# A change to a kernel

A Trainium2 kernel in raw Bass. Each change is traced through the code before it is run; then its result is given, and at the end why.

## The inputs

From the reference program:

~~~python
D_MODEL = 1024
BATCH = 1
SEQ = 512
DEPTH = 1
HEAD_DIM = 64
ATTN_GROUPS = ((128, 1), (512, 4), (2048, 16))
ATTN_HEADS_PER_GROUP = 4
ATTN_HEADS = ATTN_HEADS_PER_GROUP * len(ATTN_GROUPS)
ATTN_WIDTH = ATTN_HEADS * HEAD_DIM
ATTN_OUT_WIDTH = ATTN_HEADS_PER_GROUP * HEAD_DIM
ATTN_BLOCK = 128
ROPE_THETA = 500000.0
ROPE_DIM = HEAD_DIM // 4
RWKV_HEADS = D_MODEL // HEAD_DIM
RWKV_WIDTH = RWKV_HEADS * HEAD_DIM
DECAY_LORA = 64
ICLR_LORA = 64
GATE_LORA = 128
D_FF = 4 * D_MODEL
NORM_EPS = 1e-6
GN_EPS = 64e-5
NEG_INF = -1e30
SPLITS = (ATTN_WIDTH, ATTN_WIDTH, ATTN_WIDTH,
          RWKV_WIDTH, RWKV_WIDTH, RWKV_WIDTH,
          DECAY_LORA, ICLR_LORA, GATE_LORA,
          D_MODEL, D_MODEL)
ATTN_QKV_WIDTH = 3 * ATTN_WIDTH
SHIFT_WIDTH = 3 * RWKV_WIDTH + DECAY_LORA + ICLR_LORA + GATE_LORA
IN_WIDTH = sum(SPLITS)
DEPTH_2 = 2
PLE_DIM = 256
Q_BLOCK = 128
EPS = 1e-6
MLA_HEADS = 8
MLA_Q_RANK = 256
MLA_KV_RANK = 128
MLA_NOPE = 64
MLA_ROPE = 32
def setup_inputs(seed=0):
    out = dict(first_inputs(seed))
    for name, value in second_inputs(seed + 1).items():
        if name != "x":
            out[name + "_2"] = value
    return out
def setup_inputs(seed=0):
    import zlib
    import numpy as np
    out = dict(_drawn_inputs(seed))
    spreads = {}
    factors = {'norm_ffn_pre': 3.283,
     'iclr_a0': 5.085,
     'gn_w': 3.936,
     'gn_b': 5.45,
     'g_q_lora_2': 8.0,
     'g_kv_lora_2': 6.906,
     'g_mla_q_2': 8.0,
     'g_mla_k_2': 8.0,
     'g_diff_q_2': 4.142,
     'g_diff_k_2': 4.327,
     'lam_q1_2': 3.19,
     'lam_q2_2': 8.0,
     'lam_k2_2': 4.911,
     'g_win_q_2': 8.0,
     'g_win_k_2': 8.0,
     'conv_b_2': 4.649,
     'g_ple_in_2': 5.987}
    for name, (base, spread) in spreads.items():
        noise = np.random.default_rng([zlib.crc32(name.encode()), seed]).standard_normal(out[name].shape)
        drawn = base * np.exp(spread * noise) if base else spread * noise
        out[name] = jnp.asarray(drawn.astype(out[name].dtype))
    for name, factor in factors.items():
        out[name] = (out[name] * factor).astype(out[name].dtype)
    return out
~~~

## The kernel

This version passes the check below. Parts that the changes do not touch are left out, as marked.

~~~python
from contextlib import ExitStack
import numpy as np
import concourse.bass as bass
from concourse import mybir
F32 = mybir.dt.float32
F32R = mybir.dt.float32r
I32 = mybir.dt.int32
ALU = mybir.AluOpType
ACT = mybir.ActivationFunctionType
AX = mybir.AxisListType.X
P = 128
T = 512
NQ = T // P
# ... lines 14 to 20 left out
AH, HD = 12, 64
# ... lines 22 to 29 left out
MH, NOPE, ROPE, MV = 8, 64, 32, 64
MQ = NOPE + ROPE
# ... lines 32 to 56 left out
def weight_plan():
# ... lines 58 to 61 left out
    def four(tag, tiles, k=KD, row=0):
# ... lines 63 to 112 left out
    for l in range(LAYERS):
# ... lines 114 to 126 left out
                plan.append(("uk", [tile_of("w_ukv_2", l, 0, (h + i) * P, cols=NOPE, at_col=i * NOPE) for i in range(2)]))
            for h in range(4 * half, 4 * half + 4):
                for t in range(2):
                    plan.append(("uq", [tile_of("w_uq_2", l, t * P, h * MQ, cols=MQ)]))
# ... lines 131 to 147 left out
        for t in range(KD):
            for n in range(4):
                plan.append(("dv", [tile_of("w_in_2", l, t * P, c0 + 1024 + n * P)]))
        gate(1, G_DIFF[0], KD - G_DIFF[0])
        branch(1)
        for n in range(4):
            for t in range(KD):
                plan.append(("sqk", [tile_of("w_in_2", l, t * P, c0 + 1536 + (n + 4 * m) * HD, cols=HD, at_col=m * HD)
# ... lines 156 to 184 left out
    while len(plan) % (RAW * TILES):
        plan.append(("pad", []))
    return plan
def param_columns():
    at, n = {}, 0
    for name, cols in [("c", 8), ("ada_b", 48), ("norm_mix_pre", 8), ("norm_mix_post", 8), ("norm_ffn_pre", 8),
# ... lines 191 to 193 left out
        n += cols
    for name, cols in [("g_mix_2", 8), ("g_q_lora_2", 2), ("g_kv_lora_2", 1), ("g_mla_q_2", 1), ("g_mla_k_2", 1),
# ... lines 196 to 198 left out
        for l in range(LAYERS):
            at[name, l] = n
            n += cols
# ... lines 202 to 257 left out
class Signals:
    def __init__(self, nc, ctx):
        self.nc, self.ctx, self.of = nc, ctx, {}
    def __getitem__(self, name):
        if name not in self.of:
            self.of[name] = self.ctx.enter_context(self.nc.semaphore(name))
        return self.of[name]
class Counts:
    def __init__(self, eng, sem, step):
        self.eng, self.sem, self.last = eng, sem, step
# ... lines 268 to 272 left out
    def up(self, name):
        self.raised[name] = self.raised.get(name, 0) + 1
        self.last = name
        return 1
    def own(self):
        return self.value(self.last, self.raised[self.last])
    def due(self, name, n=1):
        self.seen[name] = self.seen.get(name, 0) + n
        return self.value(name, self.seen[name])
# ... lines 282 to 295 left out
        for now, was in zip((self.counts.raised, self.counts.seen), self.start):
            for name in now:
                d = now[name] - was.get(name, 0)
                assert d == self.per.get(name, 0), (name, d)
                now[name] += (self.n - 1) * d
def heads_of_first_block(i, h):
    return [(h, max(i - 1, 0), M_NEAR + 256 - (min(i, 1) + 1) * P),
            (GH + h, 0, M_MOD4 + (3 - i) * P),
            (2 * GH + h, 0, M_MOD16 + (3 - i) * P)]
class Buffers:
# ... lines 306 to 312 stand in the diff
        self.x = sb("x", [P, KD, T])
        self.h_hi, self.h_lo = sb("h_hi", [P, KD, T], F32R), sb("h_lo", [P, KD, T], F32R)
        with nc.sbuf_tensor("plain", [P, 2 * KD + 8, T], F32) as plain:
            self.plain = plain
        split = sb("split", [P, 2 * KD + 8, T], F32R)
        self.o_hi, self.o_lo = split[:, 0:KD], split[:, KD:2 * KD]
        self.s_hi, self.s_lo = split[:, 2 * KD:2 * KD + 4], split[:, 2 * KD + 4:]
        self.const = sb("const", [P, C_END])
        self.par = sb("par", [P, ncols])
# ... lines 322 to 327 left out
        self.psum = {"a": ctx.enter_context(nc.psum_tensor("psum_a", [P, BANKS, T], F32)),
                     "d": ctx.enter_context(nc.psum_tensor("psum_d", [P, BANKS, T], F32))}
        c = self.const
        self.ident, self.ones = c[:, C_IDENT:C_IDENT + P], c[:, C_ONES:C_ONES + P]
# ... lines 332 to 370 left out
        self.L_M, self.L_Q, self.L_K = art(0, 8), art(8, 4), art(12, 4)
# ... lines 372 to 377 left out
        self.L_KRQ, self.L_ROWS = self.plain[:, 2 * KD + 3], (art(2, 2), self.L_E6[:, 0:2])
# ... lines 379 to 383 left out
        self.L_HQ, self.L_VT = art(24, 8), ar(30)
# ... lines 385 to 389 left out
    def ar(self, at, n=1, width=None):
        w = width if width is not None else n * T
# ... lines 392 to 394 left out
    def pc(self, name, k=0, l=None):
        at = (self.cols[name] if l is None else self.cols[name, l]) + k
        return self.par[:, at:at + 1]
    def pcs(self, name, n, l=None):
        at = self.cols[name] if l is None else self.cols[name, l]
        return self.par[:, at:at + n]
def gate_bank(b, l, n):
    return b.psum["d"][:, (b.first_gate[l] + n) % BANKS]
# ... lines 403 to 409 left out
        self.ring, self.n, self.ps, self.full, self.free = ring, n, ps, full, free
# ... lines 411 to 460 left out
        pe.eng.matmul(dst, wh, lo(t), start=False, stop=False)
        m = pe.eng.matmul(dst, wl, hi(t), start=False, stop=t == k - 1)
    return m
def pe_features(pe, ring, tag, act, k=KD, ready=None):
    tl = pe.tile(ring)
    pe.eng.wait_ge(tl.free, pe.emptied(tl))
    pe_product(pe, tl.ps, tag, *act, k, ready).then_inc(tl.full, pe.up("full_" + ring))
    return tl
def pe_four(pe, ring, tag, act, ready, k=KD, between=None):
    tiles = [pe.tile(ring) for _ in range(4)]
# ... lines 471 to 474 left out
        for tl in tiles:
# ... lines 476 to 488 left out
def pe_tokens(pe, ring, tag, n, act, k=KD, between=None):
    tiles = [pe.tile(ring) for _ in range(NQ)]
    pe.eng.wait_ge(tiles[-1].free, pe.emptied(tiles[-1]))
    for t in range(k):
# ... lines 493 to 497 left out
        for q in range(NQ):
# ... lines 499 to 505 left out
            if t == k - 1:
                m.then_inc(tiles[q].full, pe.up("full_" + ring))
    return tiles[-1]
def pe_plain(pe, ring, lhsT, rhs):
    tl = pe.tile(ring)
# ... lines 511 to 515 left out
    tl = pe.tile("a")
# ... lines 517 to 520 left out
def pe_spread(pe, cols, w, rows, ring="d"):
    tl = pe.tile(ring)
# ... lines 523 to 529 left out
def pe_unused(pe, n):
    n0 = pe.opened["a"]
    pe.eng.wait_ge(pe.sem["free_a"], pe.value("full_a", n0 + 1))
    for _ in range(n):
# ... lines 534 to 543 left out
def pe_norm_direct(pe, N):
    b, tiles = pe.b, [pe.tile("a") for _ in range(NQ)]
    pe.eng.wait_ge(tiles[-1].free, pe.emptied(tiles[-1]))
    after = pe.b.psum["d"][:, pe.opened["d"] % BANKS, 0:2 * P]
    pe.eng.wait_ge(pe.sem["free_d"], pe.value("full_d", pe.opened["d"] + 1))
    for t in range(KD):
        for _ in range(UNUSED[3]):
            pe.eng.matmul(after, b.ident, b.const[:, C_MASK4:C_MASK4 + 2 * P], start=True, stop=True)
        pe.eng.wait_ge(pe.sem["sq_direct"], pe.due("sq_direct"))
        for q, tl in enumerate(tiles):
# ... lines 554 to 559 left out
    tl = pe.tile("d")
# ... lines 561 to 574 left out
    tl = pe.tile("a")
# ... lines 576 to 581 left out
    for _ in range(n):
# ... lines 583 to 586 left out
def pe_gate_halves(pe, n):
    b = pe.b
    for _ in range(n):
        half, at = pe.gate_half, pe.at
        pe.gate_half = 1 - half
        cols = slice(half * T // 2, (half + 1) * T // 2)
        tl = pe.tile("a")
# ... lines 594 to 607 left out
    n_units, turned, tl = len(units), {}, None
# ... lines 609 to 655 left out
    tl = pe.tile("d")
# ... lines 657 to 690 left out
def step_of(n0, m, old, both, new, row, v, out, whole, pt, sink=None):
# ... lines 692 to 774 left out
def of(hi, lo, at=0):
    return (lambda t: hi[:, at + t, :]), (lambda t: lo[:, at + t, :])
# ... lines 777 to 782 left out
    tl = pe.tile("d")
# ... lines 784 to 792 left out
    b, tl = pe.b, pe.tile("d")
# ... lines 794 to 803 left out
def pe_rwkv_keys(pe, j):
    b = pe.b
    tiles = [pe.tile("a") for _ in range(2)]
    pe.eng.wait_ge(tiles[1].free, pe.emptied(tiles[1]))
# ... lines 808 to 810 left out
    for n, (w, x) in enumerate(((wh, b.s_hi), (wh, b.s_lo), (wl, b.s_hi))):
        for tl, r in zip(tiles, ROWS):
# ... lines 813 to 817 left out
class PePieces:
# ... lines 819 to 821 left out
    def part(self, n):
# ... lines 823 to 825 left out
        m = pe_product(pe, self.tile.ps, self.tag, *of(b.h_hi, b.h_lo), KD, None, part=range(self.t, self.t + n))
# ... lines 827 to 838 left out
ROWS = (slice(0, HD), slice(HD, P))
def block(t):
    return lambda v, row, out: t[ROWS[row], 2 * v + out]
def pe_units(pe, ring, *terms, width=HD):
    tiles = [pe.tile(ring) for _ in range(2)]
    pe.eng.wait_ge(tiles[1].free, pe.emptied(tiles[1]))
    for v in range(4):
        for k, (lhsT, rhs) in enumerate(terms):
            for n, (row, out) in enumerate(((0, 0), (1, 1), (0, 1), (1, 0))):
                m = pe.eng.matmul(tiles[row].ps[ROWS[out], v * width:(v + 1) * width], lhsT(v, row, out), rhs(v, row, out),
                                  start=k == 0, stop=k == len(terms) - 1)
                if k == len(terms) - 1 and v == 3 and n >= 2:
                    m.then_inc(tiles[row].full, pe.up("full_" + ring))
    return tiles[1]
def pe_own_rows(pe, ring, lhsT, rhs, chunks):
    tl = pe.tile(ring)
    pe.eng.wait_ge(tl.free, pe.emptied(tl))
    for c in chunks:
        for r in ROWS:
# ... lines 858 to 860 left out
class PeChain:
# ... lines 862 to 864 left out
    def inputs(self):
        pe, b = self.pe, self.b
        for tl in (self.turned, self.inverse, self.values):
            pe.eng.wait_ge(tl.free, pe.taken(tl))
        self.solved = pe_units(pe, "a", (block(b.R_TT), lambda v, row, out: b.R_AM[ROWS[row], 2 * v + out]), width=P)
    def maps(self):
# ... lines 871 to 873 left out
        pe_units(pe, "d", (G, lambda v, row, out: b.R_BL[ROWS[row], 2 * v + out]), width=P)
# ... lines 875 to 878 left out
    def step(self, c):
        pe, b = self.pe, self.b
        pe.eng.wait_ge(self.state.free, pe.taken(self.state))
        tl = self.state = pe.tile("d")
        pe.eng.wait_ge(tl.free, pe.emptied(tl))
        for r in ROWS:
# ... lines 885 to 891 left out
def pe_rwkv(pe, j, chain):
    b = pe.b
    H, AR = of(b.h_hi, b.h_lo), b.R_AR[j % 2]
# ... lines 895 to 897 left out
    pe_features(pe, "a", "g2", of(b.s_hi, b.s_lo, 1), 1)
# ... lines 899 to 905 left out
    pe_features(pe, "d", "branch", of(b.s_hi, b.s_lo, 2), 2)
# ... lines 907 to 938 left out
    for src in (b.R_V, b.R_BH, b.R_KH):
        turned = pe_turned(pe, [src[:, q * P:(q + 1) * P] for q in range(NQ)])
    pe_units(pe, "d", (B, R))
    maps = pe_units(pe, "d", (K, lambda v, row, out: AR[ROWS[row], 2 * v + out]), width=P)
    pe_own_rows(pe, "a", lambda r, c: AR[r, c, 0], lambda r, c: b.ident[r, r], range(8))
    pe.eng.wait_ge(normal.free, pe.taken(normal))
    inverse = pe_turned(pe, [b.R_TN[:, 2 * v:2 * v + 2].rearrange("p u t -> p (u t)") for v in range(4)])
    pe.eng.wait_ge(turned.free, pe.taken(turned))
    pe.eng.wait_ge(maps.free, pe.taken(maps))
    values = pe_units(pe, "a", (block(b.R_KA[:, :, 0]), block(b.R_VN)))
# ... lines 949 to 961 stand in the diff
    m.then_inc(tl.full, pe.up("full_a"))
def pe_head_spread(pe, rows, n, width):
    pe.eng.wait_ge(pe.sem["head_inv"], pe.due("head_inv"))
    tiles = [pe.tile("d") for _ in range(n)]
    pe.eng.wait_ge(tiles[-1].free, pe.emptied(tiles[-1]))
    for g, tl in enumerate(tiles):
        part = slice(32 * g, 32 * g + 32)
        pe.eng.matmul(tl.ps[0:width], pe.b.spread[part, 0:width], rows[part], start=True, stop=True)\
            .then_inc(tl.full, pe.up("full_d"))
def pe_heads(pe, tag, n, v_tag, v_n, spread_at, gates):
    b, H = pe.b, of(pe.b.h_hi, pe.b.h_lo)
    which = b.pair[:, HD - 16:HD + 16]
    for k in range(4):
        q_last = pe_features(pe, "a", tag, H)
    if n == 1:
        k_last = pe_features(pe, "a", tag, H)
    for k in range(n - 1):
        pe_features(pe, "a", tag, H)
    pe_head_sums(pe, q_last, which, [b.L_HQ[:, t] for t in range(4)])
    if n > 1:
        k_last = pe_features(pe, "a", tag, H)
    if v_n == 1:
        v = pe_features(pe, "a", v_tag, H)
        pe_head_spread(pe, b.L_ROWS[1][:, 0], 4, P)
        pe_head_sums(pe, k_last, which, [b.L_HQ[:, 4 + t] for t in range(n)])
        pe_gate(pe, gates)
        pe_head_spread(pe, b.L_ROWS[1][:, 1], n, P)
# ... lines 989 to 994 left out
    pe_head_spread(pe, b.L_ROWS[1][:, 0], 4, P)
    pe_head_sums(pe, k_last, which, [b.L_HQ[:, 4 + t] for t in range(n)])
    v = pe_tokens(pe, "a", v_tag, v_n, H, between={spread_at: lambda: pe_head_spread(pe, b.L_ROWS[1][:, 1], n, P)})
    pe.eng.wait_ge(pe.sem["heads_ready"], pe.due("heads_ready", 2))
    pe.eng.wait_ge(v.free, pe.taken(v))
def pe_mla_inputs(pe):
    b = pe.b
    c = pe_four(pe, "a", "c", of(b.h_hi, b.h_lo), "act_lo")
# ... lines 1003 to 1005 left out
    tl = pe.tile("a")
    pe.eng.wait_ge(tl.free, pe.emptied(tl))
    for g, tiles in enumerate(((0, 1), (2,))):
        for q in range(NQ):
            for i, t in enumerate(tiles):
                m = pe.eng.matmul(tl.ps[:, NQ * g + q:NQ * g + q + 1], b.L_CQ[:, t, q * P:(q + 1) * P], b.ones[:, 0:1],
                                  start=i == 0, stop=i == len(tiles) - 1)
    m.then_inc(tl.full, pe.up("full_a"))
    pe_gate(pe)
    pe.eng.wait_ge(pe.sem["norm_inv"], pe.due("norm_inv"))
    for g in range(2):
        pe_spread(pe, b.col[:, 8 + NQ * g:8 + NQ * (g + 1)], 1, P)
    pe_gate(pe)
    pe.eng.wait_ge(pe.sem["act_lo"], pe.due("act_lo", 3))
def pe_mla_heads(pe, half):
# ... lines 1021 to 1030 stand in the diff
        pe_plain(pe, "d", b.const[0:MQ, C_PERM2:C_PERM2 + MQ], b.L_Q[0:MQ, n])
    turned_queries(0)
    turned_queries(1)
    pe_head_sums(pe, tiles[3], ones, [b.L_HQ[0:MQ, n] for n in range(4)])
    pe_gate_halves(pe, G_MLA[0])
    pe_head_spread(pe, rows[:, 1], 4, MQ)
    turned_queries(2)
    turned_queries(3)
    pe_gate_halves(pe, G_MLA[0])
    pe.eng.wait_ge(pe.sem["query_std"], pe.due("query_std"))
    tl = pe.tile("d")
# ... lines 1042 to 1047 left out
def pe_branch(pe):
    b = pe.b
    for n in range(KD):
        pe_features(pe, "d", "branch2", of(b.o_hi, b.o_lo), BW // P, ready="act_lo" if n == 0 else None)
# ... lines 1052 to 1057 left out
def pe_layer(pe, l):
    b = pe.b
    H = of(b.h_hi, b.h_lo)
# ... lines 1061 to 1065 left out
    for half in range(2):
        pe_mla_heads(pe, half)
        if half == 0:
            pe.eng.wait_ge(pe.sem["lam_parts"], pe.due("lam_parts"))
            pe_plain(pe, "a", b.ones[0:HD], b.col[0:HD, 152:154])
# ... lines 1071 to 1083 left out
    for n in range(4, KD):
        pe_features(pe, "d", "out2", H)
    def ple(n):
        for _ in range(n):
            pe_features(pe, "a", "ple", of(b.s_hi, b.s_lo), 2)
    pe.eng.wait_ge(pe.sem["act_lo"], pe.due("act_lo", 2))
# ... lines 1090 to 1094 left out
    def up(n_hidden):
        for n in range(2 * n_hidden):
            pe_features(pe, "a", "gate_up", H)
    def down(half, n_hidden):
        pe.eng.wait_ge(pe.sem["hid_lo"], pe.due("hid_lo", n_hidden))
        for n in range(KD):
            pe_features(pe, "d", "down2", of(b.o_hi, b.o_lo, G2 * half), n_hidden)
# ... lines 1102 to 1112 left out
    last = len(hidden_group(NG2 - 1))
# ... lines 1114 to 1116 left out
    b.first_gate.append(pe.opened["d"])
    pe_four(pe, "d", "pgate", H, "act_lo", between={5: lambda: pe_norm_sums(pe, b.N1), 7: lambda: pe_norm_spread(pe, "a")})
    for n in range(4, KD):
        pe_features(pe, "d", "pgate", H)
def pe_program(eng, sig, b, plan):
    pe = Pe(eng, sig, b, plan)
    H, O = of(b.h_hi, b.h_lo), of(b.o_hi, b.o_lo)
    pe.eng.wait_ge(pe.sem["c_silu"], pe.due("c_silu"))
    tl = pe.tile("d")
# ... lines 1126 to 1139 left out
    for n in range(4, 12):
        raws.append(pe_features(pe, "a", "qk", H))
# ... lines 1142 to 1155 left out
    for n in range(2):
        pe_features(pe, "a", "lora", H)
    pe_features(pe, "a", "rkv", H)
    pe.eng.wait_ge(pe.sem["act_lo"], pe.due("act_lo", 4))
    pe_rwkv_keys(pe, 0)
    pe_features(pe, "a", "rkv", H)
    pe_rwkv_length(pe)
    pe_features(pe, "a", "rkv", H)
# ... lines 1164 to 1166 left out
    pe_features(pe, "a", "gate", H)
    chain.inputs()
    pe_features(pe, "a", "gate", H)
    chain.maps()
    for first in (1, 4):
        tl = pe.tile("a")
# ... lines 1173 to 1179 left out
    tl = pe.tile("a")
# ... lines 1181 to 1186 left out
    for n in range(4, KD):
        pe_features(pe, "d", "branch", O)
# ... lines 1189 to 1193 left out
    def up():
        for n in range(4):
            pe_features(pe, "a", "up1", H)
# ... lines 1197 to 1215 left out
class Act(Counts):
    def __init__(self, eng, sem, b):
        super().__init__(eng, sem, "act_step")
# ... lines 1219 to 1223 left out
def act_square(a, N, k, t, src, src_ready=None):
# ... lines 1225 to 1230 left out
    a.eng.activation(N.sq[:, t % 2], src(t), ACT.Square).then_inc(a.sem["sq"], a.up("sq"))
    if t == k - 1:
        a.counts["sq_used"] = base + max(0, k - 2)
def act_squares(a, N, k, src, src_ready=None):
    for t in range(k):
        act_square(a, N, k, t, src, src_ready)
def act_norm_direct(a, N, src, width, dst, bias=None):
    b, base = a.b, a.counts.get("sq_read", 0)
    for t in range(KD):
# ... lines 1240 to 1243 left out
        a.eng.activation(N.sq[:, t % 2], src(t), ACT.Square).then_inc(a.sem["sq_direct"], a.up("sq_direct"))
# ... lines 1245 to 1249 left out
    a.eng.activation(b.col[:, 176:180], b.psum["a"][:, :, 0], ACT.Sqrt, bias=b.eps, scale=1.0 / width)\
        .then_inc(a.sem["act_step"], a.up("act_step"))
    a.eng.wait_ge(a.sem[a.last], a.own())
    a.eng.sem_inc(a.sem["std"], a.up("std"))
    for q in range(NQ):
        a.eng.sem_inc(a.sem["free_a"], a.up("free_a"))
    act_scaled(a, N, range(KD), dst, bias)
def act_root(a, width):
    a.eng.wait_ge(a.sem["full_a"], a.due("full_a"))
    a.eng.activation(a.b.col[:, 176:180], a.bank()[:, 0:NQ], ACT.Sqrt, bias=a.b.eps, scale=1.0 / width)\
        .then_inc(a.sem["free_a"], a.up("free_a"))
    a.eng.wait_ge(a.sem[a.last], a.own())
    a.eng.sem_inc(a.sem["std"], a.up("std"))
def act_norm(a, N, k, src, width, dst=None, bias=None, src_ready=None):
# ... lines 1264 to 1267 left out
def act_scaled(a, N, ts, dst, bias=None):
    for t in ts:
        a.eng.wait_ge(a.sem["scaled"], a.due("scaled"))
        if bias is None:
            a.eng.activation(dst(t), N.tmp[:, t % 4], ACT.Copy).then_inc(a.sem["act_hi"], a.up("act_hi"))
# ... lines 1273 to 1275 left out
def act_rwkv_copy(a, n):
# ... lines 1277 to 1280 left out
    a.eng.activation(a.b.R_U[:, n % 2, 1:], a.bank(), ACT.Copy).then_inc(a.sem["free_a"], a.up("free_a"))
    a.eng.wait_ge(a.sem[a.last], a.own())
    a.eng.sem_inc(a.sem["u_ready"], a.up("u_ready"))
def act_rwkv_keys(a, j):
# ... lines 1285 to 1289 left out
    a.eng.activation(b.R_SW, a.bank(), ACT.Sigmoid, bias=b.pc("decay_w0", j))\
        .then_inc(a.sem["free_a"], a.up("free_a"))
    a.eng.wait_ge(a.sem["full_a"], a.due("full_a"))
    a.eng.wait_ge(a.sem[a.last], a.own())
    a.eng.activation(b.R_AA, a.bank(), ACT.Sigmoid, bias=b.pc("iclr_a0", j)).then_inc(a.sem["free_a"], a.up("free_a"))
    a.eng.wait_ge(a.sem[a.last], a.own())
    a.eng.sem_inc(a.sem["wa_ready"], a.up("wa_ready"))
def act_rwkv_decays(a):
# ... lines 1298 to 1301 left out
    a.eng.activation(b.R_PB[:, :, 1:], chunks(b.R_CUM), ACT.Exp, scale=-DECAY).then_inc(a.sem["act_step"], a.up("act_step"))
    a.eng.wait_ge(a.sem[a.last], a.own())
    a.eng.activation(b.R_CUM, b.R_CUM, ACT.Exp, scale=DECAY).then_inc(a.sem["decays"], a.up("decays"))
def act_rwkv_squares(a, j):
# ... lines 1306 to 1308 left out
    a.eng.activation(b.R_KK, b.R_K, ACT.Square, scale=b.pc("k_k", j)).then_inc(a.sem["kk_sq"], a.up("kk_sq"))
def act_rwkv_length(a):
# ... lines 1311 to 1313 left out
    a.eng.activation(b.R_SW, a.bank(), ACT.Sqrt).then_inc(a.sem["free_a"], a.up("free_a"))
    a.eng.wait_ge(a.sem[a.last], a.own())
    a.eng.sem_inc(a.sem["kk_std"], a.up("kk_std"))
def act_first_gate(a, dst):
    a.eng.wait_ge(a.sem["full_a"], a.due("full_a"))
    a.eng.wait_ge(a.sem[a.last], a.own())
    a.eng.activation(dst, a.bank(), ACT.Sigmoid).then_inc(a.sem["free_a"], a.up("free_a"))
    a.eng.wait_ge(a.sem[a.last], a.own())
    a.eng.sem_inc(a.sem["gate_ready"], a.up("gate_ready"))
def act_rwkv_taken(a, dst, width=T):
    a.eng.wait_ge(a.sem["full_a"], a.due("full_a"))
    a.eng.wait_ge(a.sem[a.last], a.own())
    a.eng.activation(dst, a.bank()[:, 0:width].rearrange("p (u t) -> p u t", t=dst.shape[-1]), ACT.Copy)\
        .then_inc(a.sem["free_a"], a.up("free_a"))
# ... lines 1328 to 1335 left out
def act_rwkv(a, j):
# ... lines 1337 to 1340 left out
    a.eng.activation(b.R_G[j % 3], a.bank(), ACT.Copy).then_inc(a.sem["free_a"], a.up("free_a"))
# ... lines 1342 to 1369 left out
def act_late_gate(a, n):
    a.eng.wait_ge(a.sem["full_a"], a.due("full_a"))
    a.eng.wait_ge(a.sem[a.last], a.own())
    a.eng.activation(a.b.G_SG[n], a.bank(), ACT.Sigmoid).then_inc(a.sem["free_a"], a.up("free_a"))
    a.eng.wait_ge(a.sem[a.last], a.own())
    a.eng.sem_inc(a.sem["late_gate"], a.up("late_gate"))
def act_rwkv_centered(a):
# ... lines 1377 to 1379 left out
    a.eng.activation(b.R_SQ, b.R_YC, ACT.Square).then_inc(a.sem["yc_sq"], a.up("yc_sq"))
def act_rwkv_deviation(a):
# ... lines 1382 to 1384 left out
    a.eng.activation(b.R_STD, a.bank(), ACT.Sqrt, bias=b.gn_eps, scale=1.0 / HD)\
        .then_inc(a.sem["free_a"], a.up("free_a"))
    a.eng.wait_ge(a.sem[a.last], a.own())
    a.eng.sem_inc(a.sem["gn_std"], a.up("gn_std"))
def act_rwkv_high(a, j):
# ... lines 1390 to 1392 left out
    a.eng.activation(b.o_hi[:, j], b.R_O[:, j], ACT.Copy).then_inc(a.sem["act_hi"], a.up("act_hi"))
# ... lines 1394 to 1411 left out
def act_gate(a, n=1):
    b = a.b
    for _ in range(n):
# ... lines 1415 to 1418 left out
        a.eng.activation(b.L_GATE[a.gate], a.bank(), ACT.Copy).then_inc(a.sem["free_a"], a.up("free_a"))
        a.gate += 1
def act_gate_halves(a, n):
    b = a.b
    for _ in range(n):
        cols = slice(a.gate_half * T // 2, (a.gate_half + 1) * T // 2)
        a.eng.wait_ge(a.sem["full_a"], a.due("full_a"))
        a.eng.wait_ge(a.sem[a.last], a.own())
        a.eng.activation(b.L_GATE[a.gate][:, cols], a.bank()[:, cols], ACT.Copy).then_inc(a.sem["free_a"], a.up("free_a"))
# ... lines 1428 to 1435 left out
def act_rows(a, steps, high, gates=None, hold=False):
    b, pairs = a.b, [st.rows[2 * q:2 * q + 2] for st in steps for q in range(2)]
    for p in range(len(pairs) + 4):
        if 0 <= p - 1 < len(pairs):
            for u in pairs[p - 1]:
                a.eng.wait_ge(a.sem["s_ready"], a.due("s_ready"))
                a.eng.wait_ge(a.sem[a.last], a.own())
                a.eng.activation(u.x, u.x, ACT.Exp, bias=u.neg, scale=1.0 if u.scale is None else u.scale, accum_out=u.sum)\
                    .then_inc(a.sem["e_done"], a.up("e_done"))
            st = steps[(p - 1) // 2]
            if st.sink is not None and p % 2 == 0:
# ... lines 1447 to 1449 left out
        if 0 <= p - 2 < len(pairs):
            for u in pairs[p - 2]:
                for k, dst in u.pt:
                    a.eng.wait_ge(a.sem["full_a"], a.due("full_a"))
                    a.eng.wait_ge(a.sem[a.last], a.own())
                    a.eng.activation(dst, a.bank()[:, 0:dst.shape[1] * P].rearrange("p (k t) -> p k t", t=P), ACT.Copy)\
                        .then_inc(a.sem["free_a"], a.up("free_a"))
        if gates:
            gates(p)
        for f in range(len(steps) // 2):
# ... lines 1460 to 1464 left out
            a.eng.activation(high(f), steps[2 * f].whole, ACT.Copy).then_inc(a.sem["act_hi"], a.up("act_hi"))
def act_attention(a, units, lag=2, gates=0):
    n_units = len(units)
    for s in range(n_units + lag + 1):
        if 0 <= s - 1 < n_units:
            u = units[s - 1]
            a.eng.wait_ge(a.sem["s_ready"], a.due("s_ready"))
            if u.sink is not None:
                a.eng.wait_ge(a.sem[a.last], a.own())
                a.eng.activation(u.sunk, u.sink, ACT.Exp, bias=u.neg).then_inc(a.sem["act_step"], a.up("act_step"))
            a.eng.wait_ge(a.sem[a.last], a.own())
            a.eng.activation(u.e, u.s, ACT.Exp, bias=u.neg, scale=1.0 if u.scale is None else u.scale, accum_out=u.sum)\
                .then_inc(a.sem["e_done"], a.up("e_done"))
        act_gate_halves(a, s % 2 * halves_at(s // 2, n_units // 2, gates))
        if 0 <= s - lag < n_units and units[s - lag].v:
            u = units[s - lag]
            for b0 in range(0, len(u.v), 4):
# ... lines 1482 to 1484 left out
                a.eng.activation(u.pt[:, b0 * P:b0 * P + w], a.bank()[:, 0:w], ACT.Copy)\
                    .then_inc(a.sem["free_a"], a.up("free_a"))
# ... lines 1487 to 1491 left out
def act_output_square(a, u):
    a.eng.wait_ge(a.sem["o_written"], a.due("o_written"))
    a.eng.wait_ge(a.sem[a.last], a.own())
    a.eng.activation(u.square[0], u.o, ACT.Square, accum_out=u.square[1]).then_inc(a.sem["act_step"], a.up("act_step"))
def act_head_root(a, dst, rows, width, name):
    a.eng.wait_ge(a.sem["full_a"], a.due("full_a"))
    a.eng.wait_ge(a.sem[a.last], a.own())
    a.eng.activation(dst[0:rows], a.bank()[0:rows], ACT.Sqrt, bias=a.b.eps[0:rows], scale=1.0 / width)\
        .then_inc(a.sem["free_a"], a.up("free_a"))
    a.eng.wait_ge(a.sem[a.last], a.own())
    a.eng.sem_inc(a.sem[name], a.up(name))
def act_heads(a, n, v_width, gates):
    b = a.b
    for t in range(4):
        act_twice(a, b.L_Q[:, t], b.L_HQ[:, t], P)
    if n == 1:
        act_twice(a, b.L_K[:, 0], b.L_HQ[:, 4], P)
    for t in range(n - 1):
        act_twice(a, b.L_K[:, t], b.L_HQ[:, 4 + t], P)
    act_head_root(a, b.L_ROWS[1][:, 0], P, HD, "head_std")
    if n > 1:
        act_twice(a, b.L_K[:, n - 1], b.L_HQ[:, 3 + n], P)
    if v_width == P:
        a.eng.wait_ge(a.sem["full_a"], a.due("full_a"))
        a.eng.wait_ge(a.sem[a.last], a.own())
        a.eng.activation(b.L_VT, a.bank(), ACT.Copy).then_inc(a.sem["free_a"], a.up("free_a"))
        act_head_root(a, b.L_ROWS[1][:, 1], 32 * n, HD, "head_std")
# ... lines 1519 to 1521 left out
        a.eng.activation(b.L_V[:, :, 0:P], a.bank().rearrange("p (q n) -> p q n", q=NQ), ACT.Copy)\
            .then_inc(a.sem["free_a"], a.up("free_a"))
        return
    act_gate(a, gates)
    act_head_root(a, b.L_ROWS[1][:, 1], 32 * n, HD, "head_std")
    for q in range(NQ):
        a.eng.wait_ge(a.sem["full_a"], a.due("full_a"))
        a.eng.wait_ge(a.sem[a.last], a.own())
        a.eng.activation(b.L_V[:, q, 0:v_width], a.bank()[:, 0:v_width], ACT.Copy)\
            .then_inc(a.sem["free_a"], a.up("free_a"))
def act_twice(a, dst, sq, rows, gain=None):
    a.eng.wait_ge(a.sem["full_a"], a.due("full_a"))
    ps = a.bank()
    a.eng.wait_ge(a.sem[a.last], a.own())
    a.eng.activation(dst[0:rows], ps[0:rows], ACT.Identity, scale=1.0 if gain is None else gain[0:rows])\
        .then_inc(a.sem["act_step"], a.up("act_step"))
    a.eng.wait_ge(a.sem[a.last], a.own())
    a.eng.activation(sq[0:rows], ps[0:rows], ACT.Square).then_inc(a.sem["free_a"], a.up("free_a"))
def act_mla_inputs(a, l):
# ... lines 1541 to 1543 left out
    act_twice(a, b.L_KR, b.L_KRQ, P, b.pc("g_mla_k_2", 0, l))
    act_gate(a)
    a.eng.wait_ge(a.sem["full_a"], a.due("full_a"))
    ps = a.bank()
    for g, width in enumerate((QR, KVR)):
        name = "free_a" if g else "act_step"
# ... lines 1550 to 1553 left out
    a.eng.sem_inc(a.sem["std"], a.up("std"))
    act_gate(a)
    for n in range(3):
        a.eng.wait_ge(a.sem["scaled"], a.due("scaled"))
        a.eng.activation(b.s_hi[:, n], b.L_CN[:, n], ACT.Copy).then_inc(a.sem["act_hi"], a.up("act_hi"))
    act_gate(a)
def act_mla_heads(a, l, half):
    b = a.b
    if half == 0:
        a.eng.wait_ge(a.sem["lam_parts"], a.due("lam_parts"))
    for n in range(2):
# ... lines 1565 to 1578 stand in the diff
        a.eng.activation(b.L_V[:, q, half * 256:half * 256 + 256], a.bank()[:, 0:256], ACT.Copy)\
            .then_inc(a.sem["free_a"], a.up("free_a"))
    if half == 0:
        a.eng.wait_ge(a.sem["key_roped"], a.due("key_roped"))
    for n in range(4):
        name = "keys_joined" if n == 3 else "act_step"
        a.eng.wait_ge(a.sem[a.last], a.own())
        a.eng.activation(b.L_K[NOPE:MQ, n], b.L_KR[NOPE:MQ], ACT.Copy).then_inc(a.sem[name], a.up(name))
    act_head_root(a, b.L_ROWS[0][:, 0], P, MQ, "query_std")
    act_gate_halves(a, 2 * G_MLA[0])
def act_turned(a, gain=None):
    b = a.b
    for f in range(4):
        a.eng.wait_ge(a.sem["full_a"], a.due("full_a"))
        a.eng.activation(b.L_E[:, f], a.bank(), ACT.Identity, scale=1.0 if gain is None else gain)\
            .then_inc(a.sem["free_a"], a.up("free_a"))
        a.eng.wait_ge(a.sem[a.last], a.own())
        a.eng.sem_inc(a.sem["o_plain"], a.up("o_plain"))
        a.eng.wait_ge(a.sem[a.last], a.own())
        a.eng.activation(b.o_hi[:, f], b.L_E[:, f], ACT.Copy).then_inc(a.sem["act_hi"], a.up("act_hi"))
# ... lines 1599 to 1603 left out
def act_wide(a, dst):
    a.eng.wait_ge(a.sem["full_a"], a.due("full_a"))
    a.eng.wait_ge(a.sem[a.last], a.own())
    a.eng.activation(dst, a.bank(), ACT.Copy).then_inc(a.sem["free_a"], a.up("free_a"))
    a.eng.wait_ge(a.sem[a.last], a.own())
    a.eng.sem_inc(a.sem["inv_wide"], a.up("inv_wide"))
# ... lines 1610 to 1622 left out
def act_layer(a, l, ins):
    b, N = a.b, a.b.N1
    h, _ = of(b.h_hi, b.h_lo)
# ... lines 1626 to 1632 left out
    for half in range(2):
        act_mla_heads(a, l, half)
        if half == 0:
            a.eng.wait_ge(a.sem["full_a"], a.due("full_a"))
            a.eng.wait_ge(a.sem[a.last], a.own())
            a.eng.activation(b.col[:, 154:156], a.bank()[:, 0:2], ACT.Exp).then_inc(a.sem["free_a"], a.up("free_a"))
            a.eng.wait_ge(a.sem[a.last], a.own())
            a.eng.sem_inc(a.sem["lam_exp"], a.up("lam_exp"))
# ... lines 1641 to 1647 left out
    a.eng.activation(b.col[:, 100:116], b.col[:, 100:116], ACT.Sqrt, bias=b.eps, scale=1.0 / DV)\
        .then_inc(a.sem["act_step"], a.up("act_step"))
    a.eng.wait_ge(a.sem[a.last], a.own())
    a.eng.sem_inc(a.sem["out_std"], a.up("out_std"))
# ... lines 1652 to 1659 left out
    for n in range(KD):
        a.eng.wait_ge(a.sem["merged"], a.value("merged", a.counts["merged"] - KD + n + 1))
        a.eng.wait_ge(a.sem[a.last], a.own())
        a.eng.activation(b.h_hi[:, n], b.L_M[:, n], ACT.Copy).then_inc(a.sem["act_hi"], a.up("act_hi"))
    if 16 * (l + 1) > 0:
        a.eng.wait_ge(a.sem["pe_loaded"], a.value("pe_loaded", 16 * (l + 1)))
    for t in range(2):
        a.eng.wait_ge(a.sem[a.last], a.own())
        a.eng.activation(b.s_hi[:, t], b.L_PE[:, t], ACT.Copy).then_inc(a.sem["act_hi"], a.up("act_hi"))
    def ple(n0, n):
        for k in range(n0, n0 + n):
            a.eng.wait_ge(a.sem["full_a"], a.due("full_a"))
            a.eng.wait_ge(a.sem[a.last], a.own())
            a.eng.activation(b.Y8[:, k], a.bank(), ACT.Copy).then_inc(a.sem["free_a"], a.up("free_a"))
# ... lines 1674 to 1683 left out
    for n in range(FF2 // P):
        a.eng.wait_ge(a.sem["full_a"], a.due("full_a"))
        a.eng.wait_ge(a.sem[a.last], a.own())
        a.eng.activation(b.F_G[:, n % 2, 1:T + 1], a.bank(), ACT.Copy).then_inc(a.sem["free_a"], a.up("free_a"))
        a.eng.wait_ge(a.sem["full_a"], a.due("full_a"))
        a.eng.wait_ge(a.sem[a.last], a.own())
        a.eng.activation(b.F_U[:, n % 2], a.bank(), ACT.Copy).then_inc(a.sem["free_a"], a.up("free_a"))
        a.eng.wait_ge(a.sem[a.last], a.own())
        a.eng.sem_inc(a.sem["gu_ready"], a.up("gu_ready"))
        a.eng.wait_ge(a.sem["conv"], a.due("conv"))
        a.eng.wait_ge(a.sem[a.last], a.own())
        a.eng.activation(b.F_A, b.F_C, ACT.Gelu_apprx_tanh, bias=b.pc("conv_b_2", n, l))\
# ... lines 1696 to 1698 left out
        a.eng.activation(b.o_hi[:, n % (2 * G2)], b.F_F, ACT.Copy).then_inc(a.sem["act_hi"], a.up("act_hi"))
# ... lines 1700 to 1705 left out
def act_program(eng, sig, b, ins):
    a = Act(eng, sig, b)
    eng.sem_inc(sig["free_a"], BANKS)
    a.raised["free_a"] = BANKS
    eng.dma_start(b.par[:, :], ins["params"]).then_inc(sig["par_loaded"], 16)
    eng.dma_start(b.const[:, :], ins["const"]).then_inc(sig["const_loaded"], 16)
    for dst, src in ((b.posrow_i, ins["pos_rows"]), (b.posi[:, :], ins["pos_cols"])):
        eng.dma_start(dst, src).then_inc(sig["loaded"], 16)
    a.eng.wait_ge(a.sem["par_loaded"], a.due("par_loaded", 16))
    a.eng.activation(b.col[:, 0:8], b.pcs("c", KD), ACT.Sigmoid).then_inc(a.sem["sigmoid_c"], a.up("sigmoid_c"))
    h, hl = of(b.h_hi, b.h_lo)
# ... lines 1717 to 1725 left out
    for n in range(12):
        a.eng.wait_ge(a.sem["full_a"], a.due("full_a"))
        a.eng.wait_ge(a.sem[a.last], a.own())
        a.eng.activation((b.A_Q if n < 6 else b.A_K)[:, n % 6], a.bank(), ACT.Copy, scale=HD ** -0.5 if n < 6 else 1.0)\
            .then_inc(a.sem["free_a"], a.up("free_a"))
    for w0, w in ((0, 512), (512, 256)):
        for q in range(NQ):
            a.eng.wait_ge(a.sem["full_a"], a.due("full_a"))
            a.eng.wait_ge(a.sem[a.last], a.own())
            a.eng.activation(b.A_V[:, q, w0:w0 + w], a.bank()[:, 0:w], ACT.Copy)\
                .then_inc(a.sem["free_a"], a.up("free_a"))
    act_rows(a, row_columns(steps_1(b), b), lambda f: b.s_hi[:, 2 + f], hold=True)
    for n in range(2):
# ... lines 1739 to 1742 left out
        a.eng.activation(b.R_U[:, n, 1:], a.bank(), ACT.Copy).then_inc(a.sem["free_a"], a.up("free_a"))
        a.eng.wait_ge(a.sem[a.last], a.own())
        a.eng.sem_inc(a.sem["u_ready"], a.up("u_ready"))
# ... lines 1746 to 1748 left out
    a.eng.activation(b.R_K[0:LORA], b.R_K[0:LORA], ACT.Tanh).then_inc(a.sem["act_step"], a.up("act_step"))
    a.eng.wait_ge(a.sem[a.last], a.own())
    a.eng.sem_inc(a.sem["lora_act"], a.up("lora_act"))
    a.eng.wait_ge(a.sem[a.last], a.own())
    a.eng.activation(b.s_hi[:, 0], b.R_K, ACT.Copy).then_inc(a.sem["act_hi"], a.up("act_hi"))
# ... lines 1754 to 1756 left out
    a.eng.activation(b.R_V, b.R_V, ACT.Sigmoid).then_inc(a.sem["act_step"], a.up("act_step"))
    a.eng.wait_ge(a.sem[a.last], a.own())
    a.eng.sem_inc(a.sem["lora_act"], a.up("lora_act"))
    a.eng.wait_ge(a.sem[a.last], a.own())
    a.eng.activation(b.s_hi[:, 1], b.R_V, ACT.Copy).then_inc(a.sem["act_hi"], a.up("act_hi"))
# ... lines 1762 to 1770 left out
    for n in range(KD):
        a.eng.wait_ge(a.sem["merged"], a.due("merged"))
        a.eng.wait_ge(a.sem[a.last], a.own())
        a.eng.activation(b.h_hi[:, n], b.G_M[:, n], ACT.Copy).then_inc(a.sem["act_hi"], a.up("act_hi"))
# ... lines 1775 to 1778 left out
    for n in range(FF1 // P):
# ... lines 1780 to 1783 left out
        a.eng.activation(b.F_R[:, n % 4], a.bank(), ACT.Relu).then_inc(a.sem["free_a"], a.up("free_a"))
        a.eng.wait_ge(a.sem[a.last], a.own())
        a.eng.activation(b.o_hi[:, n % 8], b.F_R[:, n % 4], ACT.Square).then_inc(a.sem["hid_hi"], a.up("hid_hi"))
# ... lines 1787 to 1847 left out
def dve_spread_used(v):
    v.eng.wait_ge(v.sem[v.last], v.own())
    v.eng.sem_inc(v.sem["free_d"], v.up("free_d"))
def dve_norm_split(v, N, k, src, gain, hi, lo, bias=None, between=None, summed=False):
# ... lines 1852 to 1864 left out
                    .then_inc(v.sem["act_lo"], v.up("act_lo"))
            else:
                v.eng.tensor_tensor(lo(t - 1), y, high, ALU.subtract).then_inc(v.sem["act_lo"], v.up("act_lo"))
# ... lines 1868 to 1871 left out
        .then_inc(v.sem["act_lo"], v.up("act_lo"))
def dve_norm_add(v, N, gain, last=None):
# ... lines 1874 to 1910 left out
def dve_ada(v, first, last):
# ... lines 1912 to 1918 left out
    if last:
        v.eng.wait_ge(v.sem[v.last], v.own())
        v.eng.sem_inc(v.sem["ada_rows"], v.up("ada_rows"))
# ... lines 1922 to 1990 left out
    both = v.each(b.const[:, C_MASK4 + 2 * P:C_MASK4 + 3 * P], 4)
# ... lines 1992 to 2006 left out
        ps = v.units(P)
# ... lines 2008 to 2090 left out
def dve_rwkv_centered(v):
# ... lines 2092 to 2097 left out
    v.eng.sem_inc(v.sem["centered"], v.up("centered"))
# ... lines 2099 to 2118 left out
        .then_inc(v.sem["act_lo"], v.up("act_lo"))
def dve_rows(v, steps, high, low, extra=None, hold=False):
    b, pairs, base = v.b, [st.rows[2 * q:2 * q + 2] for st in steps for q in range(2)], v.counts.get("e_done", 0)
    for p in range(len(pairs) + 5):
        if p < len(pairs):
            parts = [u.masks or [b.zero.to_broadcast([P, T]) if u.dist is None else u.dist] for u in pairs[p]]
            at, least = [0, 0], [FLOOR if u.least is None else u.least for u in pairs[p]]
            for k in range(len(parts[0])):
                for i, u in enumerate(pairs[p]):
# ... lines 2128 to 2136 left out
                    if u.scale is None or u.dist is not None:
                        v.eng.tensor_scalar(u.neg, u.top, -1.0 if u.scale is None else -u.scale, None, ALU.mult)\
# ... lines 2139 to 2143 left out
            if st.sink is not None and p % 2:
# ... lines 2145 to 2150 left out
        if p % 2 and p >= 3 and p // 2 - 1 < len(steps):
            st = steps[p // 2 - 1]
            v.eng.wait_ge(v.sem["e_done"], v.value("e_done", base + 2 * (p - 1)))
            if st.sink is not None:
# ... lines 2155 to 2159 left out
        if p % 2 == 0 and 0 <= p // 2 - 2 < len(steps):
# ... lines 2161 to 2167 left out
            if p % 4 == 2:
                v.eng.wait_ge(v.sem[v.last], v.own())
                v.eng.sem_inc(v.sem["o_turned"], v.up("o_turned"))
# ... lines 2171 to 2176 left out
                .then_inc(v.sem["act_lo"], v.up("act_lo"))
    v.counts["e_done"] = base + 2 * len(pairs)
def dve_attention(v, us, lag=2, extra=None, late=None):
    b, eng = v.b, v.eng
    base = v.counts.get("e_done", 0)
    late_by = 1 if us[0].ready == "p_ready" else 0
    for s in range(len(us) + lag + 1 + late_by):
        if s < len(us):
# ... lines 2185 to 2188 left out
            if u.dist is not None:
# ... lines 2190 to 2192 left out
            at, least = 0, FLOOR if u.least is None else u.least
            for m in parts:
                w = m.shape[1]
# ... lines 2196 to 2214 left out
        if 0 <= s - lag - 1 - late_by < len(us) and us[s - lag - 1 - late_by].v:
            u = us[s - lag - 1 - late_by]
            if u.ready == "p_ready":
# ... lines 2218 to 2222 left out
                v.eng.sem_inc(v.sem["o_written"], v.up("o_written"))
            else:
                if u.sink is not None:
# ... lines 2226 to 2245 left out
def dve_head_inverse(v, rows):
    v.eng.wait_ge(v.sem["head_std"], v.due("head_std"))
    v.eng.wait_ge(v.sem[v.last], v.own())
    v.eng.reciprocal(rows, rows).then_inc(v.sem["head_inv"], v.up("head_inv"))
def dve_heads(v, heads, n):
    b = v.b
    for part, at, rows in ((heads[0:4], 0, P), (heads[4:], 1, 32 * n)):
        dve_head_inverse(v, b.L_ROWS[1][0:rows, at])
# ... lines 2254 to 2259 left out
        v.eng.sem_inc(v.sem["heads_ready"], v.up("heads_ready"))
# ... lines 2261 to 2268 left out
def dve_mla_inputs(v, l):
    b = v.b
    v.eng.wait_ge(v.sem["full_d"], v.due("full_d"))
    dve_rope(v, b.L_KR, v.bank(), slice(NOPE, MQ), b.L_CN[:, 0])
    v.eng.wait_ge(v.sem[v.last], v.own())
    v.eng.sem_inc(v.sem["key_roped"], v.up("key_roped"))
# ... lines 2275 to 2277 left out
    for n in range(4):
        if n in (0, 2):
            v.eng.wait_ge(v.sem["full_d"], v.due("full_d"))
        if n < 3:
# ... lines 2282 to 2285 left out
            v.eng.wait_ge(v.sem[v.last], v.own())
            v.eng.scalar_tensor_tensor(b.L_CN[:, n], b.L_C[:, n], gain, inv, ALU.mult, ALU.mult)\
                .then_inc(v.sem[name], v.up(name))
            v.eng.wait_ge(v.sem[v.last], v.own())
            v.eng.sem_inc(v.sem["scaled"], v.up("scaled"))
        if n:
            v.eng.wait_ge(v.sem["act_hi"], v.due("act_hi"))
            v.eng.wait_ge(v.sem[v.last], v.own())
            v.eng.tensor_tensor(b.s_lo[:, n - 1], b.L_CN[:, n - 1], b.s_hi[:, n - 1].bitcast(F32), ALU.subtract)\
# ... lines 2295 to 2304 stand in the diff
            v.eng.wait_ge(v.sem["keys_joined"], v.due("keys_joined"))
            for k in range(4):
                v.eng.wait_ge(v.sem["full_d"], v.due("full_d"))
                v.eng.wait_ge(v.sem[v.last], v.own())
                v.eng.scalar_tensor_tensor(b.L_K[0:MQ, k], b.L_K[0:MQ, k], b.col[0:MQ, 137:138], v.bank()[0:MQ], ALU.mult, ALU.mult)\
                    .then_inc(v.sem["free_d"], v.up("free_d"))
        v.eng.wait_ge(v.sem["full_d"], v.due("full_d"))
        dve_rope(v, b.L_Q[:, n], v.bank(), slice(0, MQ), b.L_M[:, 0])
    v.eng.wait_ge(v.sem["full_d"], v.due("full_d"))
# ... lines 2314 to 2317 left out
    v.eng.sem_inc(v.sem["heads_ready"], v.up("heads_ready"))
# ... lines 2319 to 2323 left out
        .then_inc(v.sem["act_lo"], v.up("act_lo"))
def dve_branch(v, first, last=False):
    b = v.b
    for n in range(KD):
        v.eng.wait_ge(v.sem["gate_ready"], v.due("gate_ready"))
        sg = b.L_GATE[n]
        if first:
# ... lines 2331 to 2334 left out
            v.eng.sem_inc(v.sem["merged"], v.up("merged"))
# ... lines 2336 to 2346 left out
def dve_splits(v, n, lo, src, hi):
    for f in range(n):
# ... lines 2349 to 2351 left out
        v.eng.tensor_tensor(lo[:, f], src(f), hi[:, f].bitcast(F32), ALU.subtract)\
            .then_inc(v.sem["act_lo"], v.up("act_lo"))
# ... lines 2354 to 2388 left out
def dve_layer(v, l):
    b, N = v.b, v.b.N1
    h, hl = of(b.h_hi, b.h_lo)
    o = of(b.o_hi, b.o_lo)
# ... lines 2393 to 2395 left out
    for k, (name, scale) in enumerate((("g_mla_q_2", MQ ** -0.5), ("g_diff_q_2", HD ** -0.5),
# ... lines 2397 to 2403 left out
    v.eng.tensor_copy(b.col[0:NOPE, 137:138], b.pc("g_mla_k_2", 0, l)[0:NOPE]).then_inc(v.sem["dve_step"], v.up("dve_step"))
# ... lines 2405 to 2432 left out
    v.eng.sem_inc(v.sem["o_done"], v.up("o_done"))
# ... lines 2434 to 2440 left out
    dve_branch(v, False, last=True)
    for t in range(2):
        v.eng.wait_ge(v.sem["act_hi"], v.due("act_hi"))
        v.eng.wait_ge(v.sem[v.last], v.own())
        v.eng.tensor_tensor(b.s_lo[:, t], b.L_PE[:, t], b.s_hi[:, t].bitcast(F32), ALU.subtract)\
            .then_inc(v.sem["act_lo"], v.up("act_lo"))
    for n in range(KD):
# ... lines 2448 to 2451 left out
        v.eng.sem_inc(v.sem["x_ready"], v.up("x_ready"))
# ... lines 2453 to 2482 left out
    for grp in range(groups + 1):
# ... lines 2484 to 2496 left out
        if grp:
            for n in range(KD):
# ... lines 2499 to 2501 left out
                if grp == groups:
                    v.eng.wait_ge(v.sem[v.last], v.own())
                    v.eng.sem_inc(v.sem["x_ready"], v.up("x_ready"))
# ... lines 2505 to 2515 left out
    for n in range(KD):
# ... lines 2517 to 2525 left out
        v.eng.sem_inc(v.sem["x_final" if l == LAYERS - 1 else "x_ready"], v.up("x_final" if l == LAYERS - 1 else "x_ready"))
# ... lines 2527 to 2532 left out
def dve_program(eng, sig, b):
    v = Dve(eng, sig, b)
    eng.sem_inc(sig["free_d"], BANKS)
# ... lines 2536 to 2599 left out
    for n, src in enumerate((b.R_K, b.R_V)):
# ... lines 2601 to 2604 left out
            .then_inc(v.sem["act_lo"], v.up("act_lo"))
# ... lines 2606 to 2625 left out
            .then_inc(v.sem["act_lo"], v.up("act_lo"))
# ... lines 2627 to 2636 left out
    for n in range(KD):
# ... lines 2638 to 2641 left out
        v.eng.sem_inc(v.sem["y_ready"], v.up("y_ready"))
# ... lines 2643 to 2658 left out
    def downs(g):
        for n in range(KD):
# ... lines 2661 to 2669 left out
            if g == FF1 // P // 4 - 1:
                v.eng.wait_ge(v.sem[v.last], v.own())
                v.eng.sem_inc(v.sem["y_ready"], v.up("y_ready"))
# ... lines 2673 to 2687 left out
def build(nc, ins, out, plan):
    blocks = len(plan) // TILES
    cols, ncols = param_columns()
    with ExitStack() as ctx:
# ... lines 2692 to 2700 left out
        def _(eng):
# ... lines 2702 to 2731 left out
        def _(eng):
# ... lines 2733 to 2754 left out
        def _(eng):
            pe_program(eng, sig, b, plan)
        @block.scalar
        def _(eng):
            act_program(eng, sig, b, ins)
        @block.vector
        def _(eng):
# ... lines 2762 to 2764 left out
    for t, (_, pieces) in enumerate(plan):
        for name, layer, row, rows, col, cols, at_row, at_col in pieces:
# ... lines 2767 to 2772 left out
def pack_params(inputs):
    cols, n = param_columns()
# ... lines 2775 to 2817 left out
~~~

## The check

Each version is built for the chip and then run in the instruction-level simulator with its race detector on. The run must end, and the outputs must be finite and agree with the reference within bounds. A version can fail by a data race, a semaphore race, a deadlock, NaN or inf, wrong values, a read of memory that it has not written, or a refusal by the build. The simulator fills memory that was never written with NaN and refuses most reads of bytes that still belong to an earlier tile. The race detector takes semaphore waits and drains, with what follows from them, as order. Queue order serves between TensorE's matmuls and transposes, except in the row-tile case below; on another engine it does not order a compute instruction's write after an earlier compute instruction's read, whatever the distance. It also counts as data races, when nothing orders them, two engines on one PSUM bank and 32-partition quadrant, reads included; two matmuls from different row tiles of one tiling mode into one bank and quadrant; and two Pool instructions in which different Q7 cores both read or both write the same 16 partitions, the cores being counted from each operand's start partition. A wait on an engine's compute instruction covers its earlier compute instructions. Most reads of SBUF or PSUM bytes last written under another tensor's name are refused, padding included.

## Change 1, to the kernel above

~~~diff
--- before.py
+++ after.py
@@ -306,7 +306,7 @@
     def __init__(self, nc, ctx, ncols, cols):
         def sb(name, shape, dt=F32):
             return ctx.enter_context(nc.sbuf_tensor(name, shape, dt))
-        self.cols, self.first_gate = cols, []
+        self.cols, self.first_gate, self.key_banks = cols, [], []
         self.raw = sb("raw", [P, RAW, TILES * P])
         self.w_hi = sb("w_hi", [P, SPLIT, TILES * P], F32R)
         self.w_lo = sb("w_lo", [P, SPLIT, TILES * P], F32R)
@@ -949,13 +949,14 @@
     if chain:
         pe_rwkv_variance(pe)
     return PeChain(pe, maps, inverse, values)
-def pe_head_sums(pe, last, which, srcs, shared=None):
+def pe_head_sums(pe, last, which, srcs, shared=None, own=None):
     if last:
         pe.eng.wait_ge(last.free, pe.taken(last))
     tl = pe.tile("a")
     pe.eng.wait_ge(tl.free, pe.emptied(tl))
     for g, src in enumerate(srcs):
-        m = pe.eng.matmul(tl.ps[32 * g:32 * g + 32], which[0:src.shape[0]], src, start=True, stop=shared is None)
+        m = pe.eng.matmul(tl.ps[32 * g:32 * g + 32], own[g] if own else which[0:src.shape[0]], src, start=True,
+                          stop=shared is None)
     if shared is not None:
         for g in range(len(srcs)):
             m = pe.eng.matmul(tl.ps[32 * g:32 * g + 32], which, shared, start=False, stop=True)
@@ -1021,10 +1022,12 @@
     b = pe.b
     ones, rows = b.ones[0:MQ, 0:32], b.L_ROWS[0]
     for n in range(2):
-        pe_features(pe, "a", "uk", of(b.s_hi, b.s_lo, 2), 1)
-    tiles = [pe_features(pe, "a", "uq", of(b.s_hi, b.s_lo), 2) for _ in range(4)]
-    pe.eng.wait_ge(pe.sem["key_sq"], pe.due("key_sq", 4))
-    pe_head_sums(pe, None, ones, [b.L_HQ[0:NOPE, 4 + n] for n in range(4)], b.L_KRQ[0:MQ])
+        b.key_banks.append(pe_features(pe, "a", "uk", of(b.s_hi, b.s_lo, 2), 1).ps)
+    tiles = [pe_features(pe, "a", "uq", of(b.s_hi, b.s_lo), 2)]
+    pe.eng.wait_ge(pe.sem["key_sq"], pe.due("key_sq", 2))
+    pe_head_sums(pe, None, ones, [b.L_HQ[r, 4 + n] for n in range(2) for r in ROWS], b.L_KRQ[0:MQ],
+                 [b.ones[r, 0:32] for n in range(2) for r in ROWS])
+    tiles += [pe_features(pe, "a", "uq", of(b.s_hi, b.s_lo), 2) for _ in range(3)]
     v = pe_tokens(pe, "a", "uv", 2, of(b.s_hi, b.s_lo, 2), 1)
     def turned_queries(n):
         pe.eng.wait_ge(tiles[n].free, pe.taken(tiles[n]))
@@ -1565,14 +1568,17 @@
         a.eng.wait_ge(a.sem["full_a"], a.due("full_a"))
         ps = a.bank()
         a.eng.wait_ge(a.sem[a.last], a.own())
-        a.eng.activation(b.L_K[0:NOPE, 2 * n], ps[0:NOPE], ACT.Copy).then_inc(a.sem["key_raw"], a.up("key_raw"))
-        a.eng.wait_ge(a.sem[a.last], a.own())
-        a.eng.activation(b.L_K[0:NOPE, 2 * n + 1], ps[NOPE:2 * NOPE], ACT.Copy).then_inc(a.sem["free_a"], a.up("free_a"))
-        a.eng.wait_ge(a.sem[a.last], a.own())
         a.eng.sem_inc(a.sem["key_raw"], a.up("key_raw"))
+        a.eng.activation(b.L_K[0:NOPE, 2 * n + 1], ps[NOPE:2 * NOPE], ACT.Copy).then_inc(a.sem["act_step"], a.up("act_step"))
+        a.eng.wait_ge(a.sem["key_low"], a.due("key_low"))
+        a.eng.wait_ge(a.sem[a.last], a.own())
+        a.eng.activation(b.L_HQ[:, 4 + n], ps, ACT.Square).then_inc(a.sem["free_a"], a.up("free_a"))
+        a.eng.wait_ge(a.sem[a.last], a.own())
+        a.eng.sem_inc(a.sem["key_sq"], a.up("key_sq"))
     for n in range(4):
         act_twice(a, b.L_Q[:, n], b.L_HQ[:, n], MQ, b.col[:, 140:141])
-    act_head_root(a, b.L_ROWS[0][:, 1], P, MQ, "head_std")
+        if n == 0:
+            act_head_root(a, b.L_ROWS[0][:, 1], P, MQ, "head_std")
     for q in range(NQ):
         a.eng.wait_ge(a.sem["full_a"], a.due("full_a"))
         a.eng.wait_ge(a.sem[a.last], a.own())
@@ -2295,10 +2301,11 @@
                 .then_inc(v.sem["act_lo"], v.up("act_lo"))
 def dve_mla_heads(v):
     b = v.b
-    for n in range(4):
+    for n in range(2):
+        ps = b.key_banks.pop(0)
         v.eng.wait_ge(v.sem["key_raw"], v.due("key_raw"))
         v.eng.wait_ge(v.sem[v.last], v.own())
-        v.eng.tensor_tensor(b.L_HQ[0:NOPE, 4 + n], b.L_K[0:NOPE, n], b.L_K[0:NOPE, n], ALU.mult).then_inc(v.sem["key_sq"], v.up("key_sq"))
+        v.eng.tensor_copy(b.L_K[0:NOPE, 2 * n], ps[0:NOPE]).then_inc(v.sem["key_low"], v.up("key_low"))
     dve_head_inverse(v, b.L_ROWS[0][:, 1])
     for n in range(4):
         if n == 2:
~~~

### Trace

1. Hunks in order.
   - `Buffers`: adds the Python list `key_banks`.
   - `pe_head_sums`: new `own`, a stationary operand per group.
   - `pe_mla_heads`: the two "uk" tiles' `ps` go into `key_banks`. The key sums move behind the first "uq" tile, wait `key_sq` for 2 instead of 4, and read `b.L_HQ[r, 4 + n]` on both row halves.
   - `act_mla_heads`: raises `key_raw` first, copies only the high half, waits `key_low`, squares all of `ps` into `L_HQ[:, 4 + n]`, and raises `key_sq`. `act_head_root` moves into trip n == 0.
   - `dve_mla_heads`: two trips instead of four, copying `ps[0:NOPE]` to `L_K[0:NOPE, 2 * n]` and raising `key_low`.

2. `key_banks` at build time. `build` calls `pe_program` ahead of `act_program`, and the vector block follows. `first_gate` is also filled on the TensorE side. Each half appends two entries and `dve_mla_heads` pops two from the front, so with halves 0 and 1 the order is 0, 1, 2, 3 on both sides. The entry is a whole-bank view, as `ps[0:NOPE]` needs. No empty pop arises.

3. Bank order in ring "a". TensorE opens uk0, uk1, uq0, key sums, uq1, uq2, uq3, then four "uv" tiles. ScalarE consumes uk0 and uk1 in its first loop, then uq0 by `act_twice` at n = 0, then the key sums by `act_head_root`, then uq1 to uq3, then four "uv". Each consumption takes one `full_a` and gives one `free_a`. For a uk tile only the Square carries `free_a`; the high copy now carries `act_step`. The orders agree. The weight plan is untouched, since the key sums take no tile from it and uk, uk, uq times four, uv is still the weight order.

4. Semaphore counts per half. `key_raw`: ScalarE raises 2, VectorE takes 2. `key_low`: VectorE raises 2, ScalarE takes 2. `key_sq`: ScalarE raises 2, TensorE takes 2. `head_std`: one raise, one `dve_head_inverse`. Each semaphore has one raising engine in the changed code, so a wait cannot be met by another engine's increment.

5. Does the handshake lock up? Trip 0: ScalarE passes `full_a` and raises `key_raw` to 1 before waiting `key_low` 1. VectorE needs only `key_raw` and its own last step, then raises `key_low`. ScalarE squares, frees the bank and raises `key_sq` to 1. Trip 1 repeats to 2. TensorE issues uk0, uk1 and uq0 before waiting for `key_sq` 2, so both uk tiles are available; uq1 is not needed for either square. ScalarE is now held for VectorE earlier than before, at uk0. In the old version the later ScalarE work at "uv" also depended on VectorE's squares through TensorE. `lam_exp`, raised only after `act_mla_heads`, follows in ScalarE's order in both versions. The lines of `dve_layer` around the call are left out, but no printed wait of VectorE ahead of it needs a ScalarE step after uk0. No cycle shows.

6. PSUM collision on a uk bank? VectorE reads `ps[0:64]`, quadrants 0 and 1, while ScalarE reads `ps[64:128]`, quadrants 2 and 3. The Trainium skill's PSUM page states that engines collide per bank and 32-partition quadrant and that different quadrants of one bank run clean. The full-height Square would meet quadrants 0 and 1, but `a.eng.wait_ge(a.sem["key_low"], a.due("key_low"))` stands ahead of it, and `key_low` rides on the completed copy. TensorE's next write to the bank follows `free_a` from that Square, hence also VectorE's read. VectorE's read follows TensorE's write through ScalarE's `full_a` wait and then `key_raw`. Ordered both ways.

7. `L_K` hazards. In half 1, slots 0 and 2 on rows 0:64 are written by VectorE where ScalarE wrote before. TensorE's reads of half 0's keys precede the uk matmuls on its queue, and the `full_a` wait behind `key_raw` covers them. VectorE's later in-place multiply waits `keys_joined`, which follows ScalarE's copies into slots 1 and 3, and waits its own last instruction for slots 0 and 2. Heads: low half to slot 2n, high half to 2n + 1, as before. The `keys_joined` copies touch rows 64:96 only, disjoint from VectorE's rows.

8. `L_HQ` hazards. Slots 4 and 5 of `art(24, 8)` are now written on all 128 partitions; `L_VT` begins at arena slot 30, while these are 28 and 29. Before, slots 28 to 31 were written on rows 0:64. Earlier VectorE accesses are covered by `key_low`, earlier TensorE reads by `full_a`, and ScalarE's own by the wait on `a.last`. Both reads, rows 0:64 and 64:128, see written data: the uk tile has two 64-column heads, so `ps` is full in all 128 rows. The remaining aliases of the arena are left out.

9. ScalarE neighbours. After `sem_inc` of `key_raw` the high copy has no further own wait, but `a.last` was waited on just ahead of that increment. The Square waits `act_step` of the copy, and `key_sq` is raised after waiting the Square's `free_a`. The increment is therefore not ahead of its data.

10. The key-sum matmuls. g = 0 uses rows 0:64 of slot 4, g = 1 rows 64:128 of slot 4, g = 2 and 3 the same of slot 5: heads 0, 1, 2, 3. `own[g]` is `ones[r, 0:32]`, on the same partitions as its moving operand, K = 64, M = 32, legal starts 0 and 64. Do two row tiles meet in one bank and quadrant? Outputs are `32 * g`, one quadrant each, so the K = 64 matmuls never do. `pe_own_rows` already mixes row halves like this in a single tile's bank.

11. The shared term. `which`, K = 96, accumulates over every quadrant with `start=False`. Its tile spans the array's rows, a different tiling mode from the 64-row tiles, so the rule on row tiles of one mode does not name the pair. Each `start=True` clears bits only in its own bank and quadrant, as the skill's PSUM page measures, and sets them for its 512 columns; the shared matmul then adds. Sums per head are square(nope) + square(rope), unchanged.

12. The earlier `act_head_root`. It writes `L_ROWS[0][:, 1]`, in `art(2, 2)`, slot 3. Its `full_a` follows `key_sq`, which follows `key_low`, so older VectorE use is still ordered ahead. TensorE's spread of half 0's row precedes on its queue. `L_M[:, 0]`, rope scratch, is slot 0. No clash.

13. Weighing: no certain fault appears. The riskiest access is the full-height Square beside VectorE's copy, closed by the `key_low` wait; the row-half-1 matmuls followed by the shared one come second, closed by the separate quadrants and differing modes. Forecast: the version passes.

Verdict before the run: it passes the check (chance of passing: 87 in 100).

### Result

The version passed the check. It also gave the right result on a Trainium2 chip.

## Why change 1 passed

A near version failed with a data race:

~~~text
PsumBankConflict: PSUM bank conflict (core 0): DVE READ(psum_a) and the earlier Activation READ(psum_a) both use PSUM bank 1, partitions 0-31, and nothing orders them: the earlier instruction is Activation instruction #495 and engine DVE is only synchronized with Activation instructions through #494.
Prior Instruction I-20048 : ACT Activation wait:S[key_raw]>=1 out=[dt.float32@arena_set+14336:[[23040, 128], [1, 512]]] in=[dt.float32@psum_a_set+512:[[2048, 128], [1, 512]], 0, 1, 0] func=ActivationFunctionType.Square  update:S[key_sq]++1
[cut]
~~~

From that version to this one:

~~~diff
--- before.py
+++ after.py
@@ -1569,10 +1569,11 @@
         ps = a.bank()
         a.eng.wait_ge(a.sem[a.last], a.own())
-        a.eng.activation(b.L_K[0:NOPE, 2 * n + 1], ps[NOPE:2 * NOPE], ACT.Copy).then_inc(a.sem["key_raw"], a.up("key_raw"))
-        a.eng.wait_ge(a.sem[a.last], a.own())
-        a.eng.activation(b.L_HQ[:, 4 + n], ps, ACT.Square).then_inc(a.sem["key_sq"], a.up("key_sq"))
+        a.eng.sem_inc(a.sem["key_raw"], a.up("key_raw"))
+        a.eng.activation(b.L_K[0:NOPE, 2 * n + 1], ps[NOPE:2 * NOPE], ACT.Copy).then_inc(a.sem["act_step"], a.up("act_step"))
         a.eng.wait_ge(a.sem["key_low"], a.due("key_low"))
         a.eng.wait_ge(a.sem[a.last], a.own())
-        a.eng.sem_inc(a.sem["free_a"], a.up("free_a"))
+        a.eng.activation(b.L_HQ[:, 4 + n], ps, ACT.Square).then_inc(a.sem["free_a"], a.up("free_a"))
+        a.eng.wait_ge(a.sem[a.last], a.own())
+        a.eng.sem_inc(a.sem["key_sq"], a.up("key_sq"))
     for n in range(4):
         act_twice(a, b.L_Q[:, n], b.L_HQ[:, n], MQ, b.col[:, 140:141])
~~~

The place most likely to break is the PSUM bank of a "uk" tile, which two engines now read. VectorE's `tensor_copy(b.L_K[0:NOPE, 2 * n], ps[0:NOPE])` reads partitions 0 to 63. ScalarE reads the high half for its copy and then all of `ps` for the Square. The check's statement counts two engines on one bank and 32-partition quadrant as a race, reads included, and the Trainium skill's PSUM page says the same of the chip.

The high copy touches other quadrants, so it may overlap VectorE's read. The Square shares quadrants 0 and 1 with it. Here `a.eng.wait_ge(a.sem["key_low"], a.due("key_low"))` stands ahead of the Square, and `key_low` rides on VectorE's copy, so the two reads are ordered.

In the near version the Square was issued before that wait, with `key_raw` raised on the high copy. Its message names exactly this pair: the prior instruction is the Square (`wait:S[key_raw]>=1`, `update:S[key_sq]++1`), and DVE's read of bank 1, partitions 0-31, is synchronized only through #494, one before the Square's #495. The wait on `key_low` there protected only the `free_a` increment. Now the Square itself carries `free_a`, so TensorE's reuse of the bank also follows both reads.

The trace in hindsight. The forecast was right. Step 6 decided it: it set the full-height Square against VectorE's copy and closed the pair with the `key_low` wait, the very pair the near version's message names. Step 2 rested partly on the order of build blocks and step 5 on left-out lines of `dve_layer`; steps 8 and 12 leaned on arena aliases that are left out. The pass settles these for the simulator, as it does the mixing of 64-row matmuls with the K = 96 shared one in steps 10 and 11. The chip run gave the right result.

To carry over. When a PSUM read is split between ScalarE and VectorE, check each instruction's bank and 32-partition quadrants, reads against reads included, and that the wait on the other engine stands before the overlapping read, not only before the bank is freed.
